# A change to a kernel

A Trainium2 kernel in raw Bass. Each change is traced through the code before it is run; then its result is given, and at the end why.

## The inputs

From the reference program:

~~~python
D_MODEL = 1024
BATCH = 1
SEQ = 256
DEPTH = 1
CHUNK = 64
N_ATTN_HEADS = 8
HEAD_DIM = 64
ATTN_WIDTH = N_ATTN_HEADS * HEAD_DIM
CONV_GROUPS = 8
CONV_WIDTH_CH = 512
CONV_K = 3
Q_BLOCK = 128
FFN_HIDDEN = int(math.ceil(8 * D_MODEL / 3 / 256) * 256)
RMS_EPS = 1e-6
_COLS = [ATTN_WIDTH, ATTN_WIDTH, ATTN_WIDTH, N_ATTN_HEADS,
         CONV_WIDTH_CH, CONV_WIDTH_CH, CONV_WIDTH_CH,
         D_MODEL, D_MODEL]
IN_COLS = sum(_COLS)
_SPLITS = list(np.cumsum(_COLS)[:-1])
MEM_LEN = 256
RET_HEADS = 4
RET_HEAD_DIM = 128
RET_WIDTH = RET_HEADS * RET_HEAD_DIM
DIFF_HEADS = 4
DIFF_HALF_DIM = 64
DIFF_V_DIM = 2 * DIFF_HALF_DIM
DIFF_WIDTH = DIFF_HEADS * DIFF_V_DIM
MIX_WIDTH = RET_WIDTH + DIFF_WIDTH
IN_COLS_2 = 4 * RET_WIDTH + 3 * DIFF_WIDTH
MEM_HEADS = 4
MEM_HEAD_DIM = D_MODEL // MEM_HEADS
D_FF = 2816
CHUNK_2 = 128
EPS = 1e-6
NEG_BIG = -1e30
_drawn_inputs = setup_inputs
def setup_inputs(seed=0):
    out = dict(first_inputs(seed))
    for name, value in second_inputs(seed + 1).items():
        if name != "x":
            out[name + "_2"] = value
    return out
def setup_inputs(seed=0):
    import zlib
    import numpy as np
    out = dict(_drawn_inputs(seed))
    spreads = {}
    factors = {'norm_ffn1_2': 8.0,
     'norm_mix_2': 4.164,
     'ret_norm_2': 8.0,
     'diff_q_norm_2': 8.0,
     'diff_k_norm_2': 8.0,
     'diff_norm_2': 64.0,
     'norm_mem_q_2': 8.0,
     'norm_mem_kv_2': 8.0,
     'mem_q_norm_2': 8.0,
     'mem_k_norm_2': 8.0,
     'norm_ffn2_2': 26.08,
     'norm_out_2': 8.384}
    for name, (base, spread) in spreads.items():
        noise = np.random.default_rng([zlib.crc32(name.encode()), seed]).standard_normal(out[name].shape)
        drawn = base * np.exp(spread * noise) if base else spread * noise
        out[name] = __import__('jax').numpy.asarray(drawn.astype(out[name].dtype))
    for name, factor in factors.items():
        out[name] = (out[name] * factor).astype(out[name].dtype)
    return out
~~~

## The kernel

This version passes the check below. Parts that the changes do not touch are left out, as marked.

~~~python
from contextlib import ExitStack
import concourse.bass as bass
from concourse import mybir
F32 = mybir.dt.float32
F32R = mybir.dt.float32r
ALU = mybir.AluOpType
ACT = mybir.ActivationFunctionType
AX = mybir.AxisListType.X
P = 128
T = 256
D = 1024
KD = D // P
HID = 2816
PAIRS = HID // (2 * P)
CH = 2048
RING = 3
EPS = 1e-6
LAM_INIT = 0.2
Q, K, V, GB, GC, HC, GATE_C, GATE_A = 0, 2, 4, 6, 8, 10, 12, 16
BR0, BR1, OUT1, MEMK = 20, 22, 24, 28
FFN = [32, 67, 128]
# ... lines 22 to 30 left out
def through_banks(chunks, first=0):
# ... lines 32 to 47 left out
ROWS = [N_X0, N_FFN0, N_FFN1, N_MIX2, N_FFN2]
# ... lines 49 to 53 left out
G_FFN1, G_MIX2, G_MEMQ, G_MEMKV, G_FFN2 = 32, 40, 48, 56, 64
CONV, RETN, DIFN, MQN, MKN, DQN, DKN, LAMQ, LAMK, BF = 80, 92, 93, 94, 96, 98, 99, 100, 101, 102
C_ID, C_ONE, C_HALVES, C_TRI, C_CAUSAL, C_END = 0, 128, 256, 384, 640, 896
def build(nc, a, out):
    with ExitStack() as ctx:
        def sb(name, shape, dt=F32):
            return ctx.enter_context(nc.sbuf_tensor(name, shape, dt))
        def sem(name):
            return ctx.enter_context(nc.semaphore(name))
# ... lines 63 to 67 left out
        act_hi, act_lo = act_both[:, :, 0, :], act_both[:, :, 1, :]
# ... lines 69 to 76 left out
        rs = sb("rs", [P, T])
        diag = sb("diag", [P, 2, P])
# ... lines 79 to 83 left out
        k_T = sb("k_T", [P, 4, T])
# ... lines 85 to 91 left out
        par = sb("par", [P, P])
# ... lines 93 to 99 left out
        small = sb("small", [P, 160])
        eps_t = sb("eps_t", [P, 1])
        idle = L0[:, 0, :]
# ... lines 103 to 139 left out
        ones = const[:, C_ONE:C_ONE + P]
# ... lines 141 to 143 left out
        eps = eps_t[:, :]
        raw_k = L1[:, :, :].rearrange("p a b -> p (a b)").rearrange("p (t n) -> p t n", t=2)
        square_sums = [norms[:, 4 * n:4 * n + 4] for n in range(10)]
        mean_sq, deviations, factors = ([norms[:, at + 2 * n:at + 2 * n + 2] for n in range(10)] for at in (40, 60, 80))
        q_eps, q_f = small[:, 58:60], small[:, 60:68]
        k_eps, k_f = small[:, 68:70], small[:, 72:80]
        diff_eps, diffk_eps = small[:, 80:82], small[:, 82:84]
        diff_f, diffk_f = small[:, 84:100], small[:, 100:116]
        do_f = small[:, 116:124]
        ro_mean, ro_f = small[:, 124:132], small[:, 132:140]
        q_sq = [h_sq, h_std]
        scratch = [sq_out[:, :], *(x[:, :, :].rearrange("p a b -> p (a b)") for x in (h_sq, h_std))]
        nmax, psum_, prec = small[:, 8:24], small[:, 24:40], small[:, 40:56]
        lam, lam_e, lam_p = small[:, 1:2], small[:, 2:4], small[:, 4:6]
        up_banks, gate_banks = (ctx.enter_context(nc.psum_tensor(n, [P, 2, 512], F32)) for n in ("up_banks", "gate_banks"))
        bank = [x[:, i, :] for x in (up_banks, gate_banks) for i in range(2)]
        bank += [ctx.enter_context(nc.psum_tensor(f"bank{i}", [P, 512], F32))[:, :] for i in range(4, 8)]
        pair = [b.rearrange("p (a t) -> p a t", a=2) for b in bank]
        quad = [b.rearrange("p (a t) -> p a t", a=4) for b in bank]
        UP, SUM, AUX, ACC = 0, 2, 3, 4
        gate_halves, up_halves = (x[:, :, :].rearrange("p m (s t) -> p m t s", s=2) for x in (gate_banks, up_banks))
        SCORES, TURN, VALUES = (ACC, ACC + 1, UP, UP + 1), (ACC + 2, SUM, SUM, UP), (ACC + 3, AUX, AUX, UP + 1)
        TURN_Q = (SUM, AUX, ACC, ACC + 1)
        DIFF_OUT, RET_OUT = (ACC + 3, SUM), (SUM, AUX)
# ... lines 168 to 172 left out
        landed = [sem(f"landed{i}") for i in range(RING)]
# ... lines 174 to 177 left out
        up_free, up_free_act = sem("up_free"), sem("up_free_act")
        ssq_done, ms_done, std_done, r_done = sem("ssq_done"), sem("ms_done"), sem("std_done"), sem("r_done")
        diag_done, rows_done, rs_done = sem("diag_done"), sem("rows_done"), sem("rs_done")
# ... lines 181 to 186 stand in the diff
        aux_done, aux_free = sem("aux_done"), sem("aux_free")
        teps_done, dqsq_done, diff_f_done = sem("teps_done"), sem("dqsq_done"), sem("diff_f_done")
        ksq_done, ksum_done, kd_done, kn_done = sem("ksq_done"), sem("ksum_done"), sem("kd_done"), sem("kn_done")
        dsum_done, dd_done, dn_done = sem("dsum_done"), sem("dd_done"), sem("dn_done")
        dt_done, dhi_done, dlo_done = sem("dt_done"), sem("dhi_done"), sem("dlo_done")
        rsum_done, rmean_done, rsq_done, rd_done = sem("rsum_done"), sem("rmean_done"), sem("rsq_done"), sem("rd_done")
        rn_done, rt_done, rhi_done, rlo_done = sem("rn_done"), sem("rt_done"), sem("rhi_done"), sem("rlo_done")
        wf_hi_done, wf_lo_done = sem("wf_hi_done"), sem("wf_lo_done")
        fz_done, fexp_done, fln_done = sem("fz_done"), sem("fexp_done"), sem("fln_done")
        logf_done, negc_done = sem("logf_done"), sem("negc_done")
        lg_done, lg_free, max_done, exp_done = sem("lg_done"), sem("lg_free"), sem("max_done"), sem("exp_done")
# ... lines 198 to 207 left out
        lam_done, lamx_done = sem("lam_done"), sem("lamx_done")
# ... lines 209 to 215 left out
        w_in, w_in2 = a["w_in"][0], a["w_in_2"][0]
        def wait_read(engine, c):
            engine.wait_ge(up_free_act if c in BY_ACT else up_free, FREED[c])
        def token_result(engine, c, t):
            if t == 0:
                engine.wait_ge(tokens_done, TOKEN_PAIRS.index(c) + 1)
            else:
                engine.wait_ge(used, c + 2)
            return bank[UP + BANK[c + t]]
        def quarter(engine, n, q):
            if q < 3:
                engine.wait_ge(acc_done, 3 * n + q + 1)
            else:
                engine.wait_ge(used, LAST[n])
            return bank[ACC + q]
# ... lines 231 to 237 stand in the diff
                            (G_MEMQ, "norm_mem_q_2"), (G_MEMKV, "norm_mem_kv_2"), (G_FFN2, "norm_ffn2_2")):
                rows(r, KD, a[name][0].rearrange("(k p) -> k p", p=P))
            rows(CONV, 12, a["conv_w"][0].rearrange("j (b p) -> (j b) p", p=P))
            rows(RETN, 1, a["ret_norm_2"])
            rows(DIFN, 1, a["diff_norm_2"])
# ... lines 243 to 252 left out
        def store(engine, t, j):
            cols = slice(512 * j, 512 * j + 512)
            engine.dma_start(out[0, P * t:P * t + P, cols], m_n[:, t, cols]).then_inc(stored, 16)
        @block.sync
        def _(sp):
            def slot(c):
                return c % RING
            def free(c):
                if isinstance(c, int) and c < RING:
                    return
                sp.wait_ge(lo_done, c - RING + 1)
# ... lines 264 to 273 left out
            def wholes(c, w, col, n):
                for i in range(n):
                    whole(c + i, w, col + 256 * i, slot(c + i))
            def norm_rows(name):
                sp.dma_start(gain_rows[:, :], a[name][0:1, :].to_broadcast([P, D])).then_inc(rows_landed, 16)
# ... lines 279 to 281 left out
            def feed_forward(base, w_g, g_col, w_u, u_col, w_d):
                whole(base, w_g, g_col, slot(base))
                whole(base + 1, w_u, u_col, slot(base + 1))
                with sp.Fori(0, PAIRS - 2) as t:
# ... lines 286 to 288 left out
                    whole(c + 2, w_u, t * 256 + (u_col + 256), slot(base + 4))
                last = base + FFN_CHUNKS - 1
# ... lines 291 to 294 left out
            for half, done in enumerate((half_landed, landed[0])):
                cols = slice(512 * half, 512 * half + 512)
                for t in range(2):
                    sp.dma_start(x_n[:, t, cols], a["x"][0, t * P:t * P + P, cols]).then_inc(x_landed[half], 16)
                sp.dma_start(stage[:, 0, half * CH // 2:(half + 1) * CH // 2].rearrange("p (k n) -> p k n", k=KD // 2),
                             w_in.rearrange("(k p) n -> p k n", p=P)[:, half * KD // 2:(half + 1) * KD // 2, 0:2 * P]
                             ).then_inc(done, 16)
            wholes(Q + 1, w_in, 256, 1)
# ... lines 303 to 310 stand in the diff
                             ).then_inc(table_landed, 16)
            wholes(GB, w_in, 1544, 14)
            for i in range(4):
# ... lines 314 to 346 left out
        def _(pe):
# ... lines 348 to 359 left out
            def up_product(dst, place, hi, lo, ready=None, base=0, halves=False, between=None):
# ... lines 361 to 369 left out
                else:
                    for k in range(KD):
                        if between is not None and k == 2:
                            between()
                        pe.wait_ge(ready, base + k + 1)
# ... lines 375 to 380 left out
            def up(c, hi, lo, ready=None, base=0, between=None):
                up_bank(c)
                up_product(pair[UP + BANK[c]], c % RING, hi, lo, ready, base, between=between)
            def up_tok(c, hi, lo, half, ready=None, base=0, after_group=None):
# ... lines 385 to 388 left out
                for t in range(2):
# ... lines 390 to 394 left out
                    for k in range(4):
                        kk = 4 * half + k
                        if ready is not None and t == 0:
                            pe.wait_ge(ready, base + kk + 1)
# ... lines 399 to 406 left out
            def factor_rows(i, to):
                pe.wait_ge(diag_done, i + 1)
                for t in range(2):
                    mm = pe.matmul(bank[to][:, t * P:t * P + P], ones, diag[:, t, :], start=True, stop=True)
                mm.then_inc(rows_done, 1)
# ... lines 412 to 422 left out
            def logits(g, first, bias):
                qt, b = g // 4, g % 4
                nk = P * (qt + 1)
                if qt:
                    pe.wait_ge(lg_free, first + g - 2)
# ... lines 428 to 456 left out
            def ffn_chunk(c, f, i, first, place):
                pe.wait_ge(ffn_lo_done, i + (f * PAIRS + 1))
                pe.wait_ge(lo_done, c + 1)
                hid_hi, hid_lo = (last_hi, last_lo) if first == "last" else (ffn_hi, ffn_lo)
                wh = w_hi[:, place, :].rearrange("p (k n) -> p k n", k=2)
                wl = w_lo[:, place, :].rearrange("p (k n) -> p k n", k=2)
                down_product(wh, wl, hid_hi, hid_lo, first == "first", acc_done if first == "last" else None,
                             k_done if f == 0 and first == "first" else None)
            def halves_product(banks, place, ready=None, base=0, between=None):
                wh = w_hi[:, place, :].rearrange("p (k n) -> p k n", k=KD)
                wl = w_lo[:, place, :].rearrange("p (k n) -> p k n", k=KD)
                def high(m, k):
                    return pe.matmul(banks[:, m, :], wh[:, k, m * P:m * P + P],
                                     act_both[:, k, :, :].rearrange("p s t -> p (s t)"),
                                     start=k == 0, stop=False, skip_group_check=True)
                def low(m, k):
                    return pe.matmul(banks[:, m, T:2 * T], wl[:, k, m * P:m * P + P], act_both[:, k, 0, :],
# ... lines 474 to 481 stand in the diff
                            mm = low(m, k)
                else:
                    for k in range(KD):
                        if between is not None and k == 2:
                            between()
                        pe.wait_ge(ready, base + k + 1)
                        for m in range(2):
                            high(m, k)
                        for m in range(2):
                            mm = low(m, k)
                mm.then_inc(used, 1)
            def feed_forward(f, prep, norm, banks_before, extra=None, between=None):
                base, n = FFN[f], f * PAIRS
# ... lines 495 to 504 stand in the diff
                    pe.wait_ge(lo_done, c + 1)
                    pe.wait_ge(gate_read, t + (n + 1))
                    halves_product(gate_banks, s[0])
                    if first:
                        pe.wait_ge(rs_done, ROWS.index(norm) + 1)
                    if first and extra is not None:
                        extra()
                    ffn_chunk(c + 1, f, t, first, s[1])
                    pe.wait_ge(lo_done, c + 3)
                    pe.wait_ge(up_read, t + (n + 1))
                    halves_product(up_banks, s[2])
                body(0, "first")
# ... lines 517 to 526 left out
                ffn_chunk(last, f, PAIRS - 1, "last", last % RING)
                pe.wait_ge(gate_read, n + PAIRS)
            pe.wait_ge(idle_ready, 1)
            for _ in range(10):
                pe.matmul(bank[AUX][:, 0:P], idle, idle, start=True, stop=True)
            pe.wait_ge(ident_landed, 16)
            pe.wait_ge(gain_landed, 16)
            pe.transpose(bank[SUM][:, 0:KD], first_rows[:, :], ident[0:KD, 0:KD]).then_inc(gain_turned, 1)
            for half in range(2):
                pe.wait_ge(x_landed[half], 32)
                for b in (2 * half, 2 * half + 1):
                    for m in range(2):
                        for t in range(2):
# ... lines 540 to 546 stand in the diff
                factor_rows(0, SUM)
            pe.wait_ge(half_lo_done, 1)
# ... lines 549 to 561 stand in the diff
                mm = three(bank[AUX][:, 0:T], wf_hi[:, k, :], wf_lo[:, k, :], act_hi[:, k, :], act_lo[:, k, :],
# ... lines 563 to 568 stand in the diff
            aux(A_LOGF)
            for t in range(2):
                mm = pe.transpose(bank[AUX][:, t * P:t * P + P], logf[:, t * P:t * P + P], ident)
            mm.then_inc(aux_done, 1)
            up(GC, act_hi, act_lo)
            aux(A_CUM)
            pe.matmul(bank[AUX][:, 0:8], tri[:, 0:P], logf_tok[:, 0, 0:8], start=True, stop=True)
            pe.matmul(bank[AUX][:, 8:16], tri[:, P:T], logf_tok[:, 0, 0:8], start=True, stop=False)
            pe.matmul(bank[AUX][:, 8:16], tri[:, 0:P], logf_tok[:, 1, 0:8], start=False, stop=True)
            pe.matmul(bank[AUX][:, T:2 * T], logf_tok[:, 0, :], tri, start=True, stop=False)
            pe.matmul(bank[AUX][:, T + P:2 * T], logf_tok[:, 1, :], tri[:, 0:P],
                      start=False, stop=True).then_inc(aux_done, 1)
            up(GC + 1, act_hi, act_lo)
# ... lines 582 to 752 left out
            def out2(j):
                s = slice((4 + 2 * j) % KD, (4 + 2 * j) % KD + 2)
                down(OUT2 + j, mix_hi[:, s, :], mix_lo[:, s, :], j == 0, acc_done if j == 3 else None,
                     between=turn_first if j == 3 else None)
# ... lines 757 to 804 left out
            def mem_output(h):
                pe.wait_ge(mixlo_done, 8 + 2 * h + 2)
                s = slice(2 * h, 2 * h + 2)
                down(OUTM + h, mix_hi[:, s, :], mix_lo[:, s, :], h == 0, acc_done if h == 3 else None,
                     between=(lambda: turn_x(S_FFN2, 0)) if h == 3 else None)
# ... lines 810 to 833 left out
        def _(act):
            copy, table_exp = ACT.Copy, ACT.Exp
            def hi(c):
                place = c % RING
                act.wait_ge(landed[place], 16 * (c // RING + 1))
                if c >= RING:
                    act.wait_ge(used, c - RING + 1)
                act.activation(w_hi[:, place, :], stage[:, place, :], copy).then_inc(hi_done, 1)
            def hi_in_loop(t, first):
                place = first % RING
                act.wait_ge(landed[place], t * 16 + 16 * (first // RING + 1))
                act.wait_ge(used, t * 3 + (first - RING + 1))
                act.activation(w_hi[:, place, :], stage[:, place, :], copy).then_inc(hi_done, 1)
            def gained(gains, col, turned, after, blocks=range(KD)):
                for b in blocks:
                    act.wait_ge(x_turned, 4 * turned + b // 2 + 1)
                    if b == 0 and after:
                        act.wait_ge(used, after)
                    act.activation(act_hi[:, b, :], pair[ACC + b // 2][:, b % 2, :], copy,
                                   scale=gains[:, col + b:col + b + 1]).then_inc(act_hi_done, 1)
            def warm(function):
                act.activation(small[:, 6:7], eps, function)
# ... lines 856 to 867 left out
            def deviation(n):
                act.wait_ge(ms_done, n + 1)
                act.activation(deviations[n], mean_sq[n], ACT.Sqrt, bias=eps, scale=1.0 / D).then_inc(std_done, 1)
            def rows_out(n, of):
                act.wait_ge(rows_done, ROWS.index(n) + 1)
                act.activation(rs[:, :], bank[of][:, 0:T], copy).then_inc(rs_done, 1)
# ... lines 874 to 876 left out
            def scaled_tok(c, t, to, r):
                act.activation(to, token_result(act, c, t), copy, scale=r[:, t:t + 1]).then_inc(up_free_act, 1)
            def exps(tile, L, nk, halves=False):
# ... lines 880 to 886 left out
                e.then_inc(exp_done, 1)
            def feed_forward(f):
                base = FFN[f]
# ... lines 890 to 892 left out
                def hidden_hi(t, i, after, to):
# ... lines 894 to 896 left out
                    act.activation(to, h_T, copy).then_inc(ffn_hi_done, 1)
                hidden(0, 0)
                hidden_hi(0, 0, None if f == 0 else FFN[f - 1] + FFN_CHUNKS, ffn_hi[:, :, :])
                with act.Fori(0, PAIRS - 2) as t:
                    hi_in_loop(t, base + 4)
                    hidden(t, 1)
                    hi_in_loop(t, base + 5)
                    hi_in_loop(t, base + 6)
                    hidden_hi(t, 1, t * 3 + (base + 4), ffn_hi[:, :, :])
                last = base + FFN_CHUNKS - 1
# ... lines 907 to 910 left out
                if last + 1 < CHUNKS:
                    hi(last + 1)
                    hi(last + 2)
# ... lines 914 to 920 stand in the diff
            act.wait_ge(half_landed, 16)
            act.activation(w_hi[:, 0, first], stage[:, 0, first], copy).then_inc(half_hi_done, 1)
# ... lines 923 to 930 stand in the diff
            deviation(N_X0)
            hi(2)
            rows_out(N_X0, SUM)
            hi(3)
            act.wait_ge(wf_landed, 16)
            act.activation(wf_hi4, wf4, copy).then_inc(wf_hi_done, 1)
            hi(4)
# ... lines 938 to 945 stand in the diff
            act.activation(fe, fe, table_exp).then_inc(fexp_done, 1)
            act.wait_ge(fexp_done, 1)
# ... lines 948 to 953 stand in the diff
            hi(10)
            hi(11)
            act.wait_ge(aux_done, A_CUM + 1)
            act.activation(negc, bank[AUX][:, T:2 * T], copy, scale=-1.0).then_inc(negc_done, 1)
# ... lines 958 to 963 left out
            def conv_hi(b):
# ... lines 965 to 967 left out
                act.activation(mix_hi[:, b, :], y_T[:, b % 2, :], copy).then_inc(mixhi_done, 1)
            def keep_probs(e, to):
                act.wait_ge(tp_done, e + 1)
                act.activation(to, quad[ACC + (e if e < 6 else e - 6) % 4], copy).then_inc(tp_free, 1)
# ... lines 972 to 991 left out
            for b in range(4):
                act.wait_ge(pv_done, b + 1)
                act.activation(mix_hi[:, 4 + b, :], pair[ACC + b][:, 0, :], copy).then_inc(mixhi_done, 1)
# ... lines 995 to 1003 left out
            for i in range(4):
# ... lines 1005 to 1007 left out
                act.activation(act_hi[:, 2 * i:2 * i + 2, :], gate_c[:, 2 * i:2 * i + 2, :], copy).then_inc(act_hi_done, 2)
            hi(26)
            def key_read(p, t):
# ... lines 1011 to 1017 left out
                act.activation(raw_k[:, t, 512 * p:512 * p + 512], src, copy).then_inc(up_free_act, 1)
            for b in range(KD):
# ... lines 1020 to 1022 left out
                act.activation(mix_hi[:, b, :], pair[b // 2][:, b % 2, :], copy,
                               scale=par[:, G_MEMKV + b:G_MEMKV + b + 1]).then_inc(mem_hi_done, 1)
# ... lines 1025 to 1080 left out
            def diff_query(j):
                src = result(DQ + j)
                act.activation(q_sq[j][:, :, :], src, ACT.Square).then_inc(dqsq_done, 1)
                act.activation(q_T[:, 2 * j:2 * j + 2, :], src, copy, scale=par[:, DQN:DQN + 1]).then_inc(up_free_act, 1)
            def diff_key_in(t):
                src = token_result(act, DK, t)
                act.activation(k_sq[t], src, ACT.Square).then_inc(ksq_done, 1)
                act.activation(k_n[t], src, copy).then_inc(up_free_act, 1)
            def diff_key_deviation(t):
# ... lines 1090 to 1092 left out
                act.activation(s, s, ACT.Sqrt, bias=diffk_eps[:, t:t + 1], scale=1.0 / 64).then_inc(kd_done, 1)
            def diff_keys(t):
                act.wait_ge(aux_done, A_DK[t] + 1)
                act.activation(k_T[:, :, t * P:t * P + P], quad[AUX], copy, scale=par[:, DKN:DKN + 1]).then_inc(aux_free, 1)
# ... lines 1097 to 1126 left out
            warm(ACT.Sqrt)
            def head_sums(bank_, t, to, place, done, function, shift=None):
                for h in range(4):
                    i = slice(4 * t + h, 4 * t + h + 1)
                    bias = 0.0 if shift is None else shift[:, i]
                    e = act.activation(place[:, h, :], quad[bank_][:, h, :], function, bias=bias, accum_out=to[:, i])
                e.then_inc(done, 1)
            def head_deviations(t, to, summed, done):
                act.wait_ge(summed, t + 1)
                s = to[:, 4 * t:4 * t + 4]
                act.activation(s, s, ACT.Sqrt, bias=eps, scale=1.0 / P).then_inc(done, 1)
            squares_of_diff = [q[:, :, :].rearrange("p a b -> p (a b)").rearrange("p (h e) -> p h e", h=4) for q in q_sq]
            for t in range(2):
                act.wait_ge(pv_done, 4 + t + 1)
                head_sums(DIFF_OUT[t], t, do_f, squares_of_diff[t], dsum_done, ACT.Square)
            for t in range(2):
                head_deviations(t, do_f, dsum_done, dd_done)
            hi(114)
            def diff_hi(t):
                act.wait_ge(dt_done, t + 1)
                if t == 0:
                    act.wait_ge(used, MEMV[1] + 2)
                act.activation(mix_hi[:, 4:8, t * P:t * P + P], quad[AUX], copy, scale=par[:, DIFN:DIFN + 1]).then_inc(dhi_done, 1)
            diff_hi(0)
# ... lines 1151 to 1173 left out
            for t in range(2):
                act.wait_ge(y_done, 4 + t + 1)
                act.activation(mix_hi[:, 0:4, t * P:t * P + P], rg_s[:, :, t * P:t * P + P], copy).then_inc(rhi_done, 1)
# ... lines 1177 to 1183 left out
            def query_in(p, t):
# ... lines 1185 to 1191 left out
                act.activation(raw_q[:, t, 512 * p:512 * p + 512], src, copy).then_inc(up_free_act, 1)
# ... lines 1193 to 1199 left out
            def mem_exps(h):
# ... lines 1201 to 1205 left out
                e.then_inc(exp_done, 1)
            def mem_out(h):
                act.wait_ge(tp_done, 9 + h + 1)
                act.activation(p_memT[:, h % 2, :, :], pair[TURN[h]], copy).then_inc(tp_free, 1)
            def mem_hi(h):
# ... lines 1211 to 1213 left out
                act.activation(mix_hi[:, 2 * h:2 * h + 2, :], pair[VALUES[h]], copy).then_inc(mixhi_done, 2)
# ... lines 1215 to 1256 left out
            for j in range(2):
                y = m_n[:, 0, 512 * j:512 * j + 512]
                act.activation(y, y, copy, scale=factors[N_OUT][:, 0:1]).then_inc(nat_done[0], 1)
# ... lines 1260 to 1262 left out
        def _(dve):
            steps = [0]
            def then(ins):
                steps[0] += 1
                ins.then_inc(dve_step, 1)
                dve.wait_ge(dve_step, steps[0])
            def over(r, n=2, p=slice(0, P)):
                return r[p, None, :].to_broadcast([p.stop - p.start, n, T])
            def lo(c):
                place = c % RING
                dve.wait_ge(hi_done, c + 1)
                dve.tensor_tensor(w_lo[:, place, :], stage[:, place, :], w_hi[:, place, :].bitcast(F32),
                                  ALU.subtract).then_inc(lo_done, 1)
            def lo_in_loop(t, first):
                place = first % RING
                dve.wait_ge(hi_done, t * 3 + (first + 1))
                dve.tensor_tensor(w_lo[:, place, :], stage[:, place, :], w_hi[:, place, :].bitcast(F32),
                                  ALU.subtract).then_inc(lo_done, 1)
            def gained(gains, col, prep, blocks=range(KD)):
                for b in blocks:
                    dve.wait_ge(act_hi_done, 8 * prep + b // 2 * 2 + 2)
                    dve.scalar_tensor_tensor(act_lo[:, b, :], pair[ACC + b // 2][:, b % 2, :], gains[:, col + b:col + b + 1],
                                             act_hi[:, b, :].bitcast(F32), ALU.mult, ALU.subtract
                                             ).then_inc(act_lo_done, 1)
            def mean_square(n):
                dve.wait_ge(ssq_done, 4 * n + 4)
                dve.tensor_tensor(mean_sq[n], square_sums[n][:, 0:2], square_sums[n][:, 2:4], ALU.add).then_inc(ms_done, 1)
            def inverse(n):
                dve.wait_ge(std_done, n + 1)
                dve.reciprocal(factors[n], deviations[n]).then_inc(r_done, 1)
# ... lines 1293 to 1300 left out
            def residual(s, q, scale=None):
                src, x = quarter(dve, s, q), of_x(x_n, q)
                if scale is None:
                    dve.tensor_tensor(x, src, x, ALU.add).then_inc(x_done, 1)
                else:
                    dve.scalar_tensor_tensor(x, src, scale, x, ALU.mult, ALU.add).then_inc(x_done, 1)
            def after_norm(n, s, rows):
# ... lines 1308 to 1315 left out
                for q in range(4):
                    x, t = of_x(x_n, q), q % 2
                    dve.scalar_tensor_tensor(x, of_x(m_n, q), factors[n][:, t:t + 1], x, ALU.mult, ALU.add).then_inc(x_done, 1)
# ... lines 1319 to 1321 left out
            def scaled(c, to, r):
                dve.tensor_tensor(to, result(c), over(r), ALU.mult).then_inc(up_free, 1)
            def softmax_max(tile, L, nk):
                o = 8 * (tile % 2)
                dve.wait_ge(dve_step, steps[0])
                dve.tensor_reduce(nmax[:, o:o + 8], L[:, :, 0:nk], AX, ALU.max, negate=True).then_inc(max_done, 1)
            def inverse_sums(tile):
                o = 8 * (tile % 2)
                dve.wait_ge(exp_done, tile + 1)
                then(dve.reciprocal(prec[:, o:o + 8], psum_[:, o:o + 8]))
                return o
            def read_scores(g, first):
                qt, b = g // 4, g % 4
                nk = P * (qt + 1)
                L = L1 if qt else L0
                dve.wait_ge(lg_done, first + g + 1)
                for i in range(2):
                    m = 2 * b + i
                    src = pair[ACC + b - b % 2 + i][:, b % 2, 0:nk]
                    if first == 0:
                        ins = dve.scalar_tensor_tensor(L[:, m, :], src, c_tok[:, qt, m:m + 1],
                                                       causal[:, T - nk:T], ALU.add, ALU.add)
                    else:
                        ins = dve.scalar_tensor_tensor(L[:, m, :], src, diff_f[:, 8 * qt + m:8 * qt + m + 1],
                                                       alibi[:, b, T - nk:T], ALU.mult, ALU.add)
                ins.then_inc(lg_free, 1)
                dve.wait_ge(lg_free, first + g + 1)
            def gate_sum(done):
                dve.wait_ge(used, done)
                dve.tensor_reduce(g_s, gate_halves, AX, ALU.add).then_inc(gate_read, 1)
            def feed_forward(f, extra=None):
                base = FFN[f]
                def gate_part(t, i):
# ... lines 1355 to 1360 left out
                    dve.tensor_tensor(g_s, g_s, over(rs), ALU.mult).then_inc(gate_scaled, 1)
                def silu_part(t, i):
                    dve.wait_ge(silu_done, t + (f * PAIRS + i + 1))
                    dve.tensor_tensor(silu, silu, over(rs), ALU.mult).then_inc(silu_scaled, 1)
                def up_part(t, i, chunk, to=ffn_lo[:, :, :], of=ffn_hi[:, :, :]):
                    n = f * PAIRS + i + 1
                    dve.wait_ge(used, t * 3 + (chunk + 1))
                    dve.tensor_reduce(u_s, up_halves, AX, ALU.add).then_inc(up_read, 1)
# ... lines 1369 to 1372 left out
                    dve.tensor_tensor(to, h_T, of.bitcast(F32), ALU.subtract).then_inc(ffn_lo_done, 1)
# ... lines 1374 to 1394 left out
            dve.memset(idle, 0.0).then_inc(idle_ready, 1)
            dve.wait_ge(gain_turned, 1)
            dve.tensor_copy(first_gain[:, :], bank[SUM][:, 0:KD]).then_inc(gain_done, 1)
# ... lines 1398 to 1401 left out
            gained(first_gain, 0, 0, range(0, 4))
            half_lo(slice(0, CH // 2), half_hi_done, half_lo_done)
            gained(first_gain, 0, 0, range(4, KD))
            half_lo(slice(CH // 2, CH), hi_done, lo_done)
# ... lines 1406 to 1410 left out
            lo(2)
            dve.wait_ge(rs_done, 1)
            def query(c):
# ... lines 1414 to 1434 stand in the diff
            dve.wait_ge(aux_free, A_F + 1)
            then(dve.tensor_scalar(fz, fz, par[:, BF:BF + 1], None, ALU.add))
# ... lines 1437 to 1451 stand in the diff
            scaled(GC, z_T[:, 0:2, 2:T + 2], rs)
            lo(11)
            dve.wait_ge(aux_done, A_CUM + 1)
            dve.wait_ge(negc_done, 1)
            dve.tensor_copy(c_tok[:, :, :].rearrange("p a b -> p (a b)"), bank[AUX][:, 0:16])
            for r in (slice(32, 64), slice(96, P)):
                ins = dve.scalar_tensor_tensor(negc[r], bank[AUX][r, T:2 * T], -1.0, negc[r].bitcast(F32),
                                               ALU.mult, ALU.subtract)
            ins.then_inc(aux_free, 1)
            dve.wait_ge(aux_free, A_CUM + 1)
            scaled(GC + 1, z_T[:, 2:4, 2:T + 2], rs)
            lo(12)
            scaled(HC, hc_T[:, 0, :, :], rs)
# ... lines 1465 to 1516 left out
            for b in range(4):
                dve.wait_ge(mixhi_done, 4 + b + 1)
                dve.tensor_tensor(mix_lo[:, 4 + b, :], pair[ACC + b][:, 0, :], mix_hi[:, 4 + b, :].bitcast(F32),
                                  ALU.subtract).then_inc(mixlo_done, 1)
# ... lines 1521 to 1523 left out
            for j in range(2):
                dve.wait_ge(used, BR0 + j + 1)
                dve.wait_ge(gates_done, 2 * j + 2)
                for i in range(2):
                    g = gate_c[:, 4 * j + 2 * i:4 * j + 2 * i + 2, :]
                    ins = dve.tensor_tensor(g, pair[ACC + 2 * j + i], g, ALU.mult)
                ins.then_inc(br_free, 1)
                lo(23 + j)
            for j in range(2):
                dve.wait_ge(gates_done, 4 + 2 * j + 2)
                for i in range(2):
# ... lines 1535 to 1540 left out
                    dve.tensor_tensor(g, pair[ACC + 2 * j + i], g, ALU.mult).then_inc(br_free, 1)
                    dve.wait_ge(br_free, 3 + 2 * j + i)
                    dve.tensor_tensor(gate_c[:, s, :], gate_c[:, s, :], g, ALU.add).then_inc(merged, 1)
# ... lines 1544 to 1550 left out
            for b in range(KD):
                dve.wait_ge(mem_hi_done, b // 2 * 2 + 2)
                dve.scalar_tensor_tensor(mix_lo[:, b, :], pair[b // 2][:, b % 2, :], par[:, G_MEMKV + b:G_MEMKV + b + 1],
                                         mix_hi[:, b, :].bitcast(F32), ALU.mult, ALU.subtract).then_inc(mem_lo_done, 1)
# ... lines 1555 to 1558 left out
            dve.scalar_tensor_tensor(k_eps, deviations[N_MEM], EPS, deviations[N_MEM], ALU.mult, ALU.mult).then_inc(keps_done, 1)
# ... lines 1560 to 1570 left out
            dve.reciprocal(k_f, k_f).then_inc(kf_done, 1)
# ... lines 1572 to 1604 left out
            dve.scalar_tensor_tensor(diff_eps, std, 64 * EPS, std, ALU.mult, ALU.mult).then_inc(teps_done, 1)
# ... lines 1606 to 1609 left out
            def diff_key_sums(t):
                dve.wait_ge(ksq_done, t + 1)
                dve.tensor_reduce(diffk_f[:, 8 * t:8 * t + 8], groups(k_sq[t]), AX, ALU.add).then_inc(ksum_done, 1)
# ... lines 1613 to 1625 left out
            dve.reciprocal(diff_f, diff_f).then_inc(diff_f_done, 1)
# ... lines 1627 to 1635 left out
            scaled(RQ, rq_T[:, 0:2, :], rs)
            for g in range(4, 6):
                read_scores(g, 8)
            dve.tensor_reduce(nmax[:, 8:12], L1[:, 0:4, :], AX, ALU.max, negate=True).then_inc(max_half, 1)
            for g in range(6, 8):
                read_scores(g, 8)
            dve.tensor_reduce(nmax[:, 12:16], L1[:, 4:8, :], AX, ALU.max, negate=True).then_inc(max_done, 1)
            def difference(tile, L, nk):
                o = inverse_sums(tile)
                odd = prec[:, o + 1:o + 8:2]
                dve.tensor_scalar(odd, odd, lam, None, ALU.mult)
                first = L[:, 0:8:2, 0:nk]
                then(dve.tensor_tensor(first, first, prec[:, o:o + 8:2, None].to_broadcast([P, 4, nk]), ALU.mult))
                for h in range(4):
                    ins = dve.scalar_tensor_tensor(L[:, 2 * h, 0:nk], L[:, 2 * h + 1, 0:nk], prec[:, o + 2 * h + 1:o + 2 * h + 2],
                                                   L[:, 2 * h, 0:nk], ALU.mult, ALU.add)
                ins.then_inc(p_done, 1)
            difference(2, L0, P)
            difference(3, L1, T)
            lo(111)
            scaled(RQ + 1, rq_T[:, 2:4, :], rs)
            lo(112)
            scaled(RK, rk_T[:, 0:2, :], rs)
            lo(113)
            scaled(RK + 1, rk_T[:, 2:4, :], rs)
            for t in range(2):
                dve.wait_ge(dd_done, t + 1)
                f = do_f[:, 4 * t:4 * t + 4]
                then(dve.reciprocal(f, f))
                dve.tensor_tensor(diff_n[:, t, :].rearrange("p (h e) -> p h e", h=4), quad[DIFF_OUT[t]],
                                  f[:, :, None].to_broadcast([P, 4, P]), ALU.mult).then_inc(dn_done, 1)
            lo(114)
            def diff_lo(t):
                dve.wait_ge(dhi_done, t + 1)
                s = slice(t * P, t * P + P)
                dve.scalar_tensor_tensor(mix_lo[:, 4:8, s], quad[AUX], par[:, DIFN:DIFN + 1], mix_hi[:, 4:8, s].bitcast(F32),
                                         ALU.mult, ALU.subtract).then_inc(dlo_done, 1)
            diff_lo(0)
            dve.wait_ge(sc_done, 1)
            for b in range(2):
                dve.tensor_tensor(a_T0[:, 2 * b:2 * b + 2, :], pair[ACC + b], decay[:, 2 * b:2 * b + 2, :], ALU.mult)
            dve.tensor_tensor(a_T1, quad[ACC + 2], decay[:, :, 0:P], ALU.mult).then_inc(at_done, 1)
# ... lines 1678 to 1698 left out
            for t in range(2):
                dve.wait_ge(rt_done, t + 1)
                g = rg_s[:, :, t * P:t * P + P]
                dve.scalar_tensor_tensor(g, quad[UP + t], par[:, RETN:RETN + 1], g, ALU.mult, ALU.mult).then_inc(y_done, 1)
            for t in range(2):
                dve.wait_ge(rhi_done, t + 1)
                s = slice(t * P, t * P + P)
                dve.tensor_tensor(mix_lo[:, 0:4, s], rg_s[:, :, s], mix_hi[:, 0:4, s].bitcast(F32), ALU.subtract).then_inc(rlo_done, 1)
# ... lines 1707 to 1719 left out
            def query_factor(b):
                dve.wait_ge(qdev_done, b + 1)
                dve.reciprocal(q_f[:, 4 * b:4 * b + 4], q_f[:, 4 * b:4 * b + 4]).then_inc(qf_done, 1)
# ... lines 1723 to 1734 left out
            def mem_normal(h):
                dve.wait_ge(exp_done, 4 + h + 1)
# ... lines 1737 to 1768 left out
            mem_lo(3)
            lo(128)
            for q in range(3):
# ... lines 1772 to 1779 stand in the diff
            lo(130)
            gate_sum(FFN[2] + 1)
            lo(131)
# ... lines 1783 to 1796 left out
        def _(pool):
            steps = [0]
            def then(ins):
# ... lines 1800 to 1811 stand in the diff
                pool.tensor_tensor(zs, zs, hc_T[:, j, :, :], ALU.mult).then_inc(z_done, 1)
            pool.wait_ge(kf_done, 1)
            for h in range(4):
# ... lines 1815 to 1819 left out
def constants():
# ... lines 1821 to 1823 left out
    tri = np.concatenate([i[:, None] <= i[None, :], np.ones((P, P))], 1)
# ... lines 1825 to 1848 left out
~~~

## The check

Each version is built for the chip and then run in the instruction-level simulator with its race detector on. The run must end, and the outputs must be finite and agree with the reference within bounds. A version can fail by a data race, a semaphore race, a deadlock, NaN or inf, wrong values, a read of memory that it has not written, or a refusal by the build. The simulator fills memory that was never written with NaN and refuses most reads of bytes that still belong to an earlier tile. The race detector takes semaphore waits and drains, with what follows from them, as order. Queue order serves between TensorE's matmuls and transposes, except in the row-tile case below; on another engine it does not order a compute instruction's write after an earlier compute instruction's read, whatever the distance. It also counts as data races, when nothing orders them, two engines on one PSUM bank and 32-partition quadrant, reads included; two matmuls from different row tiles of one tiling mode into one bank and quadrant; and two Pool instructions in which different Q7 cores both read or both write the same 16 partitions, the cores being counted from each operand's start partition. A wait on an engine's compute instruction covers its earlier compute instructions. Most reads of SBUF or PSUM bytes last written under another tensor's name are refused, padding included.

## Change 1, to the kernel above

~~~diff
--- before.py
+++ after.py
@@ -181,6 +181,7 @@
         acc_done, acc_squared, m_gained = sem("acc_done"), sem("acc_squared"), sem("m_gained")
         keps_done, kdev_done, kf_done = sem("keps_done"), sem("kdev_done"), sem("kf_done")
         kscaled_done, k_turned, k_done = sem("kscaled_done"), sem("k_turned"), sem("k_done")
+        eps_ready = sem("eps_ready")
         zeroed, par_turned, par_ready = sem("zeroed"), sem("par_turned"), sem("par_ready")
         x_turned, x_done = sem("x_turned"), sem("x_done")
         act_hi_done, act_lo_done = sem("act_hi_done"), sem("act_lo_done")
@@ -231,7 +232,7 @@
         def of_x(x, q):
             return x[:, q % 2, 512 * (q // 2):512 * (q // 2) + 512]
         def parameters(engine):
-            engine.wait_ge(zeroed, 1)
+            engine.wait_ge(zeroed, 2)
             def rows(r, n, src, cols=P, at=0):
                 engine.dma_start(par_rows[r:r + n, at:at + cols], src).then_inc(par_landed, 16)
             for r, name in ((G_MIX_PRE, "norm_mix_pre"), (G_FFN_PRE, "norm_ffn_pre"), (G_FFN1, "norm_ffn1_2"), (G_MIX2, "norm_mix_2"),
@@ -303,8 +304,8 @@
             sp.dma_start(const[:, P:C_END], a["consts"][:, P:C_END]).then_inc(const_landed, 16)
             wholes(K, w_in, 256 * 2, 1)
             sp.dma_start(wf[:, :, :], w_in.rearrange("(k p) n -> p k n", p=P)[:, :, 1536:1544]).then_inc(wf_landed, 16)
+            wholes(K + 1, w_in, 256 * 3, 1)
             parameters(sp)
-            wholes(K + 1, w_in, 256 * 3, 1)
             token_pair(V, w_in, 1024)
             for r in range(0, P, 32):
                 sp.dma_start(sel[r:r + 32, :, :], a["consts"][0:32, C_END:C_END + 1024].rearrange("p (h m) -> p h m", h=8)
@@ -474,8 +475,6 @@
                                      start=False, stop=k == KD - 1, skip_group_check=True)
                 if ready is None:
                     for m in range(2):
-                        if between is not None and m:
-                            between()
                         for k in range(KD):
                             high(m, k)
                         for k in range(KD):
@@ -495,10 +494,11 @@
                 pe.wait_ge(lo_done, base + 1)
                 aux(A_BEFORE_FFN[f])
                 halves_product(gate_banks, base % RING, act_lo_done, 8 * prep, between)
+                factor_rows(ROWS.index(norm), ACC)
                 pe.wait_ge(lo_done, base + 2)
                 for c in banks_before:
                     wait_read(pe, c)
-                halves_product(up_banks, (base + 1) % RING, between=lambda: factor_rows(ROWS.index(norm), ACC))
+                halves_product(up_banks, (base + 1) % RING)
                 s = [(base + 2 + j) % RING for j in range(3)]
                 def body(t, first):
                     c = base + 2 + t * 3
@@ -540,7 +540,7 @@
                             d0 = (2 * b + m) * P
                             mm = pe.transpose(pair[ACC + b][:, m, t * P:t * P + P], x_n[:, t, d0:d0 + P], ident)
                     mm.then_inc(x_turned, 1)
-                for _ in range(6 + 8 * half):
+                for _ in range(0 if half else 12):
                     pe.matmul(bank[AUX][:, 0:P], idle, idle, start=True, stop=True)
             def first_factors():
                 pe.wait_ge(const_landed, 16)
@@ -549,13 +549,11 @@
             up_product(pair[UP], 0, act_hi, act_lo, act_lo_done, 0, halves=True)
             pe.wait_ge(gain_done, 1)
             up(Q + 1, act_hi, act_lo, between=first_factors)
+            up(K, act_hi, act_lo)
+            up(K + 1, act_hi, act_lo)
             pe.wait_ge(par_landed, 16 * 24)
             pe.wait_ge(rs_done, 1)
             pe.transpose(bank[SUM][:, 0:P], par_rows[:, :], ident).then_inc(par_turned, 1)
-            up(K, act_hi, act_lo)
-            up(K + 1, act_hi, act_lo)
-            pe.wait_ge(par_ready, 2)
-            pe.matmul(bank[SUM][:, 0:2], ones, lam_p, start=True, stop=True).then_inc(lam_done, 1)
             pe.wait_ge(wf_lo_done, 1)
             aux(A_F)
             for k in range(KD):
@@ -563,6 +561,8 @@
                            k == 0, k == KD - 1)
             mm.then_inc(aux_done, 1)
             tokens(V, act_hi, act_lo)
+            pe.wait_ge(par_ready, 2)
+            pe.matmul(bank[SUM][:, 0:2], ones, lam_p, start=True, stop=True).then_inc(lam_done, 1)
             up(GB, act_hi, act_lo)
             up(GB + 1, act_hi, act_lo)
             pe.wait_ge(logf_done, 1)
@@ -914,7 +914,8 @@
             act.dma_start(ident, a["consts"][:, C_ID:C_ID + P]).then_inc(ident_landed, 16)
             act.dma_start(first_rows[:, :], a["norm_mix_pre"][0].rearrange("(k p) -> k p", p=P)).then_inc(gain_landed, 16)
             act.wait_ge(idle_ready, 1)
-            act.activation(diag[:, 0, 0:1], idle[:, 0:1], copy)
+            act.wait_ge(eps_ready, 1)
+            warm(ACT.Sqrt)
             first, second = slice(0, CH // 2), slice(CH // 2, CH)
             act.wait_ge(gain_done, 1)
             gained(first_gain, 0, 0, 0, range(0, 4))
@@ -923,8 +924,6 @@
             gained(first_gain, 0, 0, 0, range(4, KD))
             act.wait_ge(landed[0], 16)
             act.activation(w_hi[:, 0, second], stage[:, 0, second], copy).then_inc(hi_done, 1)
-            act.wait_ge(zeroed, 6)
-            warm(ACT.Sqrt)
             hi(1)
             for q in range(4):
                 square(N_X0, q, of_x(x_n, q))
@@ -938,8 +937,6 @@
             hi(5)
             hi(6)
             hi(7)
-            act.wait_ge(lam_done, 1)
-            act.activation(lam_e, bank[SUM][:, 0:2], table_exp).then_inc(lamx_done, 1)
             act.wait_ge(r_done, N_X0 + 1)
             scaled_tok(V, 0, v_tok[:, 0, :], factors[N_X0])
             act.wait_ge(fz_done, 1)
@@ -948,6 +945,8 @@
             act.activation(fe, fe, ACT.Ln, bias=1.0).then_inc(fln_done, 1)
             hi(8)
             scaled_tok(V, 1, v_tok[:, 1, :], factors[N_X0])
+            act.wait_ge(lam_done, 1)
+            act.activation(lam_e, bank[SUM][:, 0:2], table_exp).then_inc(lamx_done, 1)
             act.wait_ge(table_landed, 64)
             act.activation(sel_r, sel, copy)
             hi(9)
@@ -1414,21 +1413,21 @@
                 src, b = result(c), 2 * (c - Q)
                 dve.scalar_tensor_tensor(q_T[:, b:b + 2, :], src, 0.125, over(rs), ALU.mult, ALU.mult).then_inc(up_free, 1)
             query(Q)
-            dve.wait_ge(zeroed, 6)
+            dve.wait_ge(zeroed, 5)
             lo(3)
             query(Q + 1)
             dve.wait_ge(wf_hi_done, 1)
             dve.tensor_tensor(wf_lo4, wf4, wf_hi4.bitcast(F32), ALU.subtract).then_inc(wf_lo_done, 1)
+            lo(4)
+            scaled(K, k_T[:, 0:2, :], rs)
+            lo(5)
+            scaled(K + 1, k_T[:, 2:4, :], rs)
             dve.wait_ge(par_turned, 1)
             dve.tensor_copy(par[:, :], bank[SUM][:, 0:P]).then_inc(par_ready, 1)
             dve.wait_ge(par_ready, 1)
             dve.tensor_tensor(lam_p[0:64, 0:1], par[0:64, LAMQ:LAMQ + 1], par[0:64, LAMK:LAMK + 1], ALU.mult)
             dve.tensor_tensor(lam_p[64:P, 1:2], par[64:P, LAMQ:LAMQ + 1], par[64:P, LAMK:LAMK + 1], ALU.mult
                               ).then_inc(par_ready, 1)
-            lo(4)
-            scaled(K, k_T[:, 0:2, :], rs)
-            lo(5)
-            scaled(K + 1, k_T[:, 2:4, :], rs)
             lo(6)
             dve.wait_ge(aux_done, A_F + 1)
             dve.tensor_tensor(fz, bank[AUX][:, 0:T], rs[:, :], ALU.mult).then_inc(aux_free, 1)
@@ -1437,15 +1436,15 @@
             dve.scalar_tensor_tensor(fe, fz, -1.0, fz, ALU.mult, ALU.min).then_inc(fz_done, 1)
             lo(7)
             lo(8)
-            dve.wait_ge(lamx_done, 1)
-            then(dve.tensor_tensor(lam, lam_e[:, 1:2], lam_e[:, 0:1], ALU.subtract))
-            then(dve.tensor_scalar(lam, lam, -LAM_INIT, None, ALU.add))
-            then(dve.tensor_scalar(par[:, DIFN:DIFN + 1], par[:, DIFN:DIFN + 1], 1.0 - LAM_INIT, None, ALU.mult))
             dve.wait_ge(fln_done, 1)
             dve.scalar_tensor_tensor(logf, fz, 0.0, fe, ALU.min, ALU.subtract).then_inc(logf_done, 1)
             scaled(GB, gb_T[:, 0:2, :], rs)
             lo(9)
             scaled(GB + 1, gb_T[:, 2:4, :], rs)
+            dve.wait_ge(lamx_done, 1)
+            then(dve.tensor_tensor(lam, lam_e[:, 1:2], lam_e[:, 0:1], ALU.subtract))
+            then(dve.tensor_scalar(lam, lam, -LAM_INIT, None, ALU.add))
+            then(dve.tensor_scalar(par[:, DIFN:DIFN + 1], par[:, DIFN:DIFN + 1], 1.0 - LAM_INIT, None, ALU.mult))
             lo(10)
             dve.wait_ge(aux_done, A_LOGF + 1)
             dve.tensor_copy(logf_tok[:, :, :].rearrange("p t q -> p (t q)"), bank[AUX][:, 0:2 * P]).then_inc(aux_free, 1)
@@ -1772,8 +1771,9 @@
                 residual(S_FFN2, q)
             gained(par, G_FFN2, 6, range(0, 2))
             residual(S_FFN2, 3)
-            gained(par, G_FFN2, 6, range(2, KD))
+            gained(par, G_FFN2, 6, range(2, 4))
             lo(129)
+            gained(par, G_FFN2, 6, range(4, KD))
             mean_square(N_FFN2)
             inverse(N_FFN2)
             spread(N_FFN2)
@@ -1800,12 +1800,12 @@
                 steps[0] += 1
                 ins.then_inc(pool_step, 1)
                 pool.wait_ge(pool_step, steps[0])
+            pool.memset(eps_t[:, :], EPS).then_inc(eps_ready, 1)
+            pool.memset(small[:, :], 0.0).then_inc(zeroed, 1)
             pool.memset(par_rows[:, :], 0.0).then_inc(zeroed, 1)
-            pool.memset(small[:, :], 0.0).then_inc(zeroed, 1)
             pool.memset(wf_hi.bitcast(F32), 0.0).then_inc(zeroed, 1)
             pool.memset(wf_lo.bitcast(F32), 0.0).then_inc(zeroed, 1)
             pool.memset(z_T[:, :, 0:2], 0.0).then_inc(zeroed, 1)
-            pool.memset(eps_t[:, :], EPS).then_inc(zeroed, 1)
             for j in range(2):
                 wait_read(pool, HC + j)
                 zs = z_T[:, 2 * j:2 * j + 2, 2:T + 2]
~~~

### Trace

1. Hunks, in the diff's order.
 - `eps_ready` is a new semaphore.
 - `parameters` waits for `zeroed` 2 instead of 1.
 - SP queues chunk `K + 1` (3, slot 0) ahead of `parameters(sp)`.
 - `halves_product` loses its `between` call in the `ready is None` arm.
 - In the PE `feed_forward`, `factor_rows(..., ACC)` stands between the gate and up products.
 - Idle matmuls into `bank[AUX]` go from 6 and 14 to 12 and 0.
 - PE runs `up(K)` and `up(K + 1)` before the `par_rows` transpose into `bank[SUM]`. The `lam_p` matmul moves behind `tokens(V)`.
 - ACT: `warm(ACT.Sqrt)` moves to the front behind `eps_ready`. The `diag` activation and `act.wait_ge(zeroed, 6)` go. The `lam_e` exp moves behind `scaled_tok(V, 1)`.
 - DVE: `zeroed` 6 becomes 5. The `par` copy moves behind `scaled(K + 1)`, and the lambda arithmetic behind `scaled(GB + 1)`. The `gained` blocks of FFN2 are split around `lo(129)`.
 - Pool: `eps_t` is set first (`eps_ready`), then `small`, `par_rows`, `wf_hi`, `wf_lo`, `z_T` (`zeroed` 1 to 5).

2. `parameters`: the DMA rows write `par_rows`, whose memset is now the second `zeroed` increment. Pool alone is seen to increment `zeroed`, so 2 means that `small` and `par_rows` are both set. The order is closed by `engine.wait_ge(zeroed, 2)`.

3. SP order: chunk 3 goes to slot 0 and `free(3)` waits for `lo_done` 1. That increment comes from `half_lo(slice(CH // 2, CH), hi_done, lo_done)`, which depends on neither `par_landed` nor `zeroed`. `token_pair(V, ...)` follows `parameters`, which waits only on Pool. No cycle arises.

4. `halves_product`: does any caller still pass `between` with `ready` None? The printed ones are `halves_product(gate_banks, s[0])`, `halves_product(up_banks, s[2])` and the up product without `between`; the gate product passes `act_lo_done`, and its arm still calls `between()` at k == 2. `factor_rows` into ACC: do readers of ACC remain? The gate product waits `pe.wait_ge(ready, base + k + 1)` up to 8·prep + 8, so DVE's last `gained` read of `pair[ACC + ...]` is complete, and DVE waited on the ACT reads through `act_hi_done`. ACC is clear. `diag_done` comes from `spread`, which needs nothing from the up product in the printed lines.

5. Idle matmuls write `bank[AUX]` only, with start and stop set; the count carries no semaphore. Harmless.

6. PE, DVE and ACT orders, checked for deadlock.
 - PE: Q, Q+1, K, K+1, then `par_landed`, the transpose, A_F, V, `par_ready` 2, the lambda matmul, GB.
 - DVE: `lo(4)`, scaled K (`used` 3), `lo(5)`, scaled K+1 (`used` 4), then `par_turned`, which PE reaches without V. `hi(5)` on ACT needs `used` 3, which is K. Nothing waits backwards.
 - V needs `lo_done` 5 and 6, given by `lo(4)` and `lo(5)`, both before the `par_turned` wait.
 - ACT's `lam_done` wait stands behind `hi(8)`, which needs `used` 6, met by V. PE issues the lambda matmul next, before GB. DVE's `lamx_done` wait stands behind `lo(9)`. `hi(9)` needs `used` 7 (GB), and ACT is past the exp by then. No ring closes.

7. `bank[SUM]`: factor rows are read by ACT under `rs_done`, and PE waits `pe.wait_ge(rs_done, 1)` before the transpose. DVE reads the transpose and raises `par_ready`; PE waits for 2 before the lambda matmul overwrites SUM. ACT reads under `lam_done`. These closures hold in the printed lines.

8. `lam_p`: DVE writes two half-columns, and the matmul reads all of `small[:, 4:6]`. The rest comes from the Pool memset, under `dve.wait_ge(zeroed, 5)`. With `small` first in the chain, 5 covers it.

9. The early warm: ACT runs `act.wait_ge(idle_ready, 1)`, `act.wait_ge(eps_ready, 1)`, `warm(ACT.Sqrt)`. The body is `act.activation(small[:, 6:7], eps, function)`. The read of `eps_t` is ordered by `eps_ready`. The destination is column 6 of `small`. Who else writes those bytes? Pool: `pool.memset(small[:, :], 0.0).then_inc(zeroed, 1)`, all 160 columns, issued after the `eps_t` memset. `eps_ready` 1 is raised by that earlier memset's completion, so it covers nothing that follows it. `idle_ready` comes from DVE's `dve.memset(idle, 0.0)`, before any DVE wait on `zeroed`. Does anything earlier on ACT wait for `zeroed`? The removed `act.wait_ge(zeroed, 6)` was the printed one, and it stood right before the old warm. No printed semaphore orders ACT's write of `small[:, 6:7]` against Pool's memset of the same bytes. The Trainium skill's overview says that engines have separate instruction streams and synchronize only through semaphores. In time, too, both start just after the `eps_t` memset completes. That is two unordered writes to the same SBUF bytes: a data race on every schedule.

10. The same removed wait also stood before ACT's `act.activation(wf_hi4, wf4, copy)`. Pool's `memset(wf_hi...)` is the third `zeroed`. If `wf_hi4` is a view of `wf_hi` (its definition is left out), is it still ordered? ACT comes there through `ms_done`, `rows_done`, `hi(3)` (`used` 1) and `wf_landed`; the `wf` DMA is queued before SP's own `zeroed` wait. DVE's `zeroed` 5 wait comes after `query(Q)`, and `hi(3)` needs only `lo_done` 1 and PE's first product. No printed path leads from the third memset to this write, so it looks like a second unordered pair.

11. DVE's `wf_lo4` write follows `zeroed` 5, so it is ordered. The FFN2 split `range(2, 4)`, `lo(129)`, `range(4, KD)` keeps blocks 0 to 7 in order. `lo(129)` needs `hi(129)`, whose place on ACT is in left-out lines.

12. Weighed: the `small[:, 6:7]` overlap is certain from printed lines and comes at the very start of the run; the `wf_hi` pair comes later. The value left in column 6 appears to be scratch, so wrong numbers would not be the first sign. The forecast is that the race detector reports ACT's warm write against Pool's memset of `small`.

Verdict before the run: it fails with a data race (chance of passing: 4 in 100).

### Result

The version failed with a data race.

~~~text
RaceCondition: Single-core race (core 0)
WRITE(small) without proper synchronization with prior op WRITE(small) which is Pool instruction #6, but this WRITE is only synchronized with Pool instructions through #5.
Prior Instruction I-6449 :  PL Memset out=[dt.float32@small_set:[[160, 128], [1, 160]]] mode=Const constant=0  update:S[zeroed]++1
Current Instruction I-4488 : ACT Activation wait:S[eps_ready]>=1 out=[dt.float32@small_set+6:[[160, 128], [1, 1]]] in=[dt.float32@eps_t_set:[[1, 128], [1, 1]], 0, 1, 0] func=ActivationFunctionType.Sqrt 
~~~

## Trying a fix

Step 9 found it: `eps_ready` 1 reaches Pool instruction #5, while the `small` memset is #6 and ACT's I-4488 writes `small+6`. Swapping the memsets puts `small` under the same wait. Step 10's `wf_hi4` pair needs ACT to wait for `zeroed` 3.

~~~diff
--- before.py
+++ after.py
@@ -933,4 +933,5 @@
             hi(3)
             act.wait_ge(wf_landed, 16)
+            act.wait_ge(zeroed, 3)
             act.activation(wf_hi4, wf4, copy).then_inc(wf_hi_done, 1)
             hi(4)
@@ -1801,6 +1802,6 @@
                 ins.then_inc(pool_step, 1)
                 pool.wait_ge(pool_step, steps[0])
+            pool.memset(small[:, :], 0.0).then_inc(zeroed, 1)
             pool.memset(eps_t[:, :], EPS).then_inc(eps_ready, 1)
-            pool.memset(small[:, :], 0.0).then_inc(zeroed, 1)
             pool.memset(par_rows[:, :], 0.0).then_inc(zeroed, 1)
             pool.memset(wf_hi.bitcast(F32), 0.0).then_inc(zeroed, 1)
~~~

The wait on the `eps_t` memset now covers the earlier `small` memset, and `zeroed` 3 covers `wf_hi` before ACT fills it. The counts 1 to 5 of `zeroed` keep their meaning, so `parameters` at 2 and DVE at 5 still hold. Pool's memsets wait for nothing, so no new deadlock arises. The remaining risk is a second fault in the reordered PE, ACT and DVE lines, where the bank assignments and some waits are left out. Chance of passing: 85 in 100.

The patched version passed the check.

The run confirms that no race is left on `small` and that nothing else fails; the patched version was not run on a chip. It cures the fault with real order and keeps the early `warm(ACT.Sqrt)`, which now also waits for the `small` memset. The added `act.wait_ge(zeroed, 3)` treats `wf_hi4` as a view of `wf_hi`, a guess at a left-out definition; no run tested that hunk alone, so its need is not proven.

## Why change 1 failed

The check takes semaphore waits as order, and a wait on an engine's compute instruction covers that instruction and its earlier compute instructions, not the next. In the passing kernel `act.wait_ge(zeroed, 6)` stood before the warm and covered all of Pool's opening memsets.

The Trainium skill's architecture page calls unsynced access to the same memory a real hazard. Here either order leaves column 6 holding 0 or the warm result, and no printed view of `small` reads column 6, so on a chip the reported pair would likely change no result (not run).

The trace in hindsight. Step 9 decided it and holds. Recounted: `hi(3)` needs `used` 1, `hi(5)` needs 3, `hi(8)` needs 6, `hi(9)` needs 7; `wf_hi` is the third `zeroed` increment both in the failing order and in the patched version.

Step 10's second pair rests on the left-out definition of `wf_hi4`. The first run stopped at the earlier pair, and the patched version already carries the wait for it, so no run shows whether that pair raced. Step 4 on `diag_done` and step 9 on `idle_ready` lean partly on left-out lines. For step 9 the message settles it; for step 4 the passing run shows that the order completes without deadlock, not which left-out lines make it so.

To carry over. When one wait on a shared count is replaced by a narrower semaphore, list every buffer that the waiting instruction reads and writes, its scratch destination included, and check that each buffer's initializer is, on its engine, the instruction that raises the new semaphore or, where that is a compute instruction, an earlier compute instruction, or is ordered against the access by another wait or a drain. Then do the same for later instructions that leaned on the removed wait.
